# A change to a kernel

A Trainium2 kernel in raw Bass. Each change is traced through the code before it is run; then its result is given, and at the end why.

## The inputs

From the reference program:

~~~python
D_MODEL = 1024
BATCH = 1
SEQ = 1024
DEPTH = 1
CTX_LEN = 256
GRID_W = 64
DN_HEADS = 4
DN_DK = 128
DN_DV = 128
SSM_HEADS = 8
SSM_P = 64
SSM_N = 128
SSM_G = 2
CHUNK = 64
CONV_K = 3
N_EXPERTS = 16
EC_CAPACITY_FACTOR = 2
D_EXPERT = 512
EPS = 1e-6
DN_QK = DN_HEADS * DN_DK
DN_VW = DN_HEADS * DN_DV
SSM_DI = SSM_HEADS * SSM_P
SSM_BC = SSM_G * SSM_N
D_MIX = DN_VW + SSM_DI
CONV_SPLITS = (DN_QK, DN_QK, DN_VW, SSM_DI, SSM_BC, SSM_BC)
CONV_CH = sum(CONV_SPLITS)
REST_SPLITS = (DN_VW, SSM_DI, 2 * DN_HEADS, 2 * DN_HEADS, 2 * SSM_HEADS)
D_IN_PROJ = CONV_CH + sum(REST_SPLITS)
kernel_name = "hybrid_dit_deltanet_ssd_ecmoe"
_drawn_inputs = setup_inputs
def setup_inputs(seed: int = 0) -> dict:
    key = jax.random.key(seed)
    ks = jax.random.split(key, 24)
    f32 = jnp.float32
    def nrm(k, shape, scale):
        return jax.random.normal(k, shape, f32) * scale
    def a_log(k, shape):
        return jnp.log(jax.random.uniform(k, shape, f32, 1.0, 16.0))
    def dt_bias(k, shape):
        dt = jnp.exp(jax.random.uniform(k, shape, f32, float(np.log(1e-3)), float(np.log(1e-1))))
        return dt + jnp.log(-jnp.expm1(-dt))
    return {
        "x": nrm(ks[0], (BATCH, SEQ, D_MODEL), 1.0),
        "c": nrm(ks[1], (BATCH, D_MODEL), 1.0),
        "ctx": nrm(ks[2], (BATCH, CTX_LEN, D_MODEL), 1.0),
        "c_ctx": nrm(ks[3], (D_MODEL,), 1.0),
        "ada_w": nrm(ks[4], (DEPTH, D_MODEL, 6 * D_MODEL), 0.3 * D_MODEL ** -0.5),
        "ada_b": nrm(ks[5], (DEPTH, 6 * D_MODEL), 0.02),
        "norm_g": 1.0 + nrm(ks[6], (DEPTH, 4, D_MODEL), 0.1),
        "w_in": nrm(ks[7], (DEPTH, D_MODEL, D_IN_PROJ), D_MODEL ** -0.5),
        "conv_w": nrm(ks[8], (DEPTH, CONV_CH, CONV_K, CONV_K), 1.0 / CONV_K),
        "conv_b": nrm(ks[9], (DEPTH, CONV_CH), 0.02),
        "dn_A_log": a_log(ks[10], (DEPTH, 2, DN_HEADS)),
        "dn_dt_bias": dt_bias(ks[11], (DEPTH, 2, DN_HEADS)),
        "dn_norm_g": 1.0 + nrm(ks[12], (DEPTH, DN_DV), 0.1),
        "ssm_A_log": a_log(ks[13], (DEPTH, 2, SSM_HEADS)),
        "ssm_dt_bias": dt_bias(ks[14], (DEPTH, 2, SSM_HEADS)),
        "ssm_D": 1.0 + nrm(ks[15], (DEPTH, SSM_HEADS), 0.1),
        "ssm_norm_g": 1.0 + nrm(ks[16], (DEPTH, SSM_DI), 0.1),
        "w_out": nrm(ks[17], (DEPTH, D_MIX, D_MODEL), D_MIX ** -0.5),
        "router_w": nrm(ks[18], (DEPTH, D_MODEL, N_EXPERTS), D_MODEL ** -0.5),
        "exp_w_gate": nrm(ks[19], (DEPTH, N_EXPERTS, D_MODEL, D_EXPERT), D_MODEL ** -0.5),
        "exp_w_up": nrm(ks[20], (DEPTH, N_EXPERTS, D_MODEL, D_EXPERT), D_MODEL ** -0.5),
        "exp_w_down": nrm(ks[21], (DEPTH, N_EXPERTS, D_EXPERT, D_MODEL), D_EXPERT ** -0.5),
    }
def setup_inputs(seed=0):
    import zlib
    import numpy as np
    out = dict(_drawn_inputs(seed))
    spreads = {}
    factors = {'ctx': 31.077,
     'c_ctx': 33.638,
     'conv_b': 3.783,
     'dn_A_log': 3.173,
     'dn_norm_g': 3.249,
     'ssm_D': 30.134,
     'ssm_A_log': 3.371,
     'ssm_dt_bias': 2.968,
     'ssm_norm_g': 3.802}
    for name, (base, spread) in spreads.items():
        noise = np.random.default_rng([zlib.crc32(name.encode()), seed]).standard_normal(out[name].shape)
        drawn = base * np.exp(spread * noise) if base else spread * noise
        out[name] = jnp.asarray(drawn.astype(out[name].dtype))
    for name, factor in factors.items():
        out[name] = (out[name] * factor).astype(out[name].dtype)
    return out
~~~

## The kernel

This version passes the check below. Parts that the changes do not touch are left out, as marked.

~~~python
from contextlib import ExitStack
import concourse.bass as bass
from concourse import mybir
P = 128
F32 = mybir.dt.float32
U32 = mybir.dt.uint32
ALU = mybir.AluOpType
ACT = mybir.ActivationFunctionType
AX = mybir.AxisListType
EPS = 1e-6
NEG = -1.0e30
def hybrid_block(nc, x, c, ctx, c_ctx, ada_w, ada_b, norm_g, w_in, conv_w, conv_b, dn_A_log, dn_dt_bias,
                 dn_norm_g, ssm_A_log, ssm_dt_bias, ssm_D, ssm_norm_g, w_out, router_w,
                 exp_w_gate, exp_w_up, exp_w_down, out):
    T, D = x.shape[1:]
    TC = ctx.shape[1]
    DN_H, DK, SSM_H, SSM_P, SSM_G, GW = 4, 128, 8, 64, 2, 64
    KD = D // P
# ... lines 19 to 21 left out
    E_N, F = exp_w_gate.shape[1], exp_w_gate.shape[3]
# ... lines 23 to 35 left out
    BL = 32
    NB = P // BL
# ... lines 38 to 54 left out
    with ExitStack() as es:
# ... lines 56 to 58 left out
        def sem(name):
            if name not in sems:
                sems[name] = es.enter_context(nc.semaphore(name))
            return sems[name]
        ident = sb("ident", [P, P])
# ... lines 64 to 96 left out
        def take(n):
            at[0] += n
            assert at[0] <= AREA, at[0]
            return arena[:, at[0] - n:at[0]]
        kT = take(DN_H * TA).rearrange("p (h t) -> p h t", h=DN_H)
        qT = take(DN_H * T).rearrange("p (h t) -> p h t", h=DN_H)
        BT = take(SSM_G * TA).rearrange("p (h t) -> p h t", h=SSM_G)
# ... lines 104 to 159 left out
        ps = [es.enter_context(nc.psum_tensor(f"ps{i}", [P, 512], F32)) for i in range(8)]
# ... lines 161 to 241 left out
        def heads(ap, h=DN_H):
            return ap.rearrange("p (h n) -> p h n", h=h)
# ... lines 244 to 253 left out
        E, AT, Xd, Yd, W, Y, Q, kgT, qgT, QE, ktail, R, U, S = ([] for _ in range(14))
        E8, xdt, xw, hs, ost, XY = ([] for _ in range(6))
        for d in range(2):
            for lst in (W, Y, Q, kgT, qgT):
                lst.append(take(L4).rearrange("p (h n) -> p h n", h=DN_H))
            if d == 1:
                at[0] = W0 + KD * TA + KD * P
                for lst in (E, AT):
                    for _ in range(2):
# ... lines 263 to 273 left out
        for _ in range(2):
# ... lines 275 to 321 left out
        def pe_scan(pe):
            mm = nc.tensor.matmul
            def per_head(out, lhsT, rhs):
                for h in range(DN_H):
                    last = mm(out[:, h * P:(h + 1) * P], lhsT[:, h, :], rhs[:, h, :], start=True, stop=True)
# ... lines 327 to 356 left out
            def solve(step):
# ... lines 358 to 362 left out
                else:
                    rhs = heads(vtok[:, tile_of(step), :])
                per_head(bB[d], Y[d], rhs).then_inc(sem("s_xr"), 1)
            def outputs(step):
# ... lines 367 to 372 left out
                for h in range(DN_H):
                    o = bC[d][:, h * P:(h + 1) * P]
                    mm(o, qgT[d][:, h, :], S[d][:, h, :], start=True, stop=False)
                    last = mm(o, QE[d][:, h, :], U[d][:, h, :], start=False, stop=True)
# ... lines 377 to 382 left out
            def from_state(step):
# ... lines 384 to 387 left out
                for g in range(SSM_G):
                    last = mm(D_[:, g * 256:(g + 1) * 256], CT[:, g, cols(t)],
                              flat(hs[d][:, g * HPG:(g + 1) * HPG, :]), start=True, stop=True)
                last.then_inc(sem("s_fs"), 1)
            def from_chunk(step):
# ... lines 393 to 396 left out
                for h in range(SSM_H):
                    for half in (slice(0, P // 2), slice(P // 2, P)):
                        last = mm(D_[half, h * SSM_P:(h + 1) * SSM_P], E8[d][:, h, half], xdt[d][:, h, :],
                                  start=True, stop=True)
                last.then_inc(sem("s_fc"), 1)
            def to_state(step):
# ... lines 403 to 406 left out
                for g in range(SSM_G):
                    last = mm(D_[:, g * 256:(g + 1) * 256], Btok[:, t, g * P:(g + 1) * P],
# ... lines 409 to 440 left out
        def act_scan(act):
# ... lines 442 to 449 left out
            def scaled_x(step):
# ... lines 451 to 454 left out
                for h in range(SSM_H):
                    last = a(xdt[d][:, h, :], xtok[:, t, h * SSM_P:(h + 1) * SSM_P], ACT.Copy,
                             scale=sp[:, t, d, DN_H + h:DN_H + h + 1])
                last.then_inc(sem("s_xd"), 1)
            def tail_k(step):
# ... lines 460 to 462 left out
                for h in range(DN_H):
                    last = a(ktail[d][:, h, :], ktail[d][:, h, :], ACT.Copy, scale=wtail[:, t, d, h:h + 1])
                last.then_inc(sem("s_kt"), 1)
            def evac(src, dst, step, after, name):
                d, n = step
                act.wait_ge(sem(after[0]), after[1])
                a(flat(dst), src[:], ACT.Copy).then_inc(sem(name), 1)
            for s in range(-2, 2 * NS):
# ... lines 471 to 488 left out
                if lat(own):
# ... lines 490 to 493 left out
                    a(ost[d][:, 0:QK], bC[d][:], ACT.Copy).then_inc(sem("s_o"), 1)
# ... lines 495 to 502 left out
        def dve_scan(dve, link):
# ... lines 504 to 513 left out
            def block_p(step):
                d, n = step
                dve.wait_ge(sem("s_blk"), part(4, step, 2))
                v.tensor_tensor(Y[d], Yd[d], heads(bA[d][:]), ALU.subtract).then_inc(sem("s_py"), 1)
            def block_y(step):
                d, n = step
                dve.wait_ge(sem("s_blk"), part(4, step, 4))
                v.tensor_tensor(Y[d], Y[d], heads(bA[d][:]), ALU.add).then_inc(sem("s_py"), 1)
# ... lines 522 to 546 left out
            def y_off(step):
# ... lines 548 to 551 left out
                v.tensor_tensor(heads(ost[d][:, QK:QK + DI], SSM_H), heads(d_bank("yoff", step)[:], SSM_H),
# ... lines 553 to 592 left out
        def pool_scan(pool):
# ... lines 594 to 616 left out
            def tail_x(step):
# ... lines 618 to 621 left out
                p.tensor_tensor(xw[d], heads(xtok[:, t, :], SSM_H), bc(wtail[:, t, d, SM], SSM_P), ALU.mult)\
# ... lines 623 to 651 left out
        def sp_scan(sp_, last_in):
# ... lines 653 to 663 left out
            def load_at(step):
# ... lines 665 to 669 left out
                for b in range(NB - 1):
                    rows = slice(BL * (b + d), BL * (b + d + 1))
                    cc = slice(BL * (b + 1), P) if d == 0 else slice(0, BL * (b + 1))
                    sp_.dma_start(AT[d][rows, :, cc], kk[rows, :, cc]).then_inc(sem(f"ld_at{d}"), 16)
            def load_xy(step):
# ... lines 675 to 678 left out
                for dst, x_ in ((Xd[d], 0), (Yd[d], 1)):
                    xy = xy_dram[d, x_, t].rearrange("h b (j i) -> b j h i", i=BL)
                    for b in range(NB):
                        rows = slice(BL * b, BL * (b + 1))
# ... lines 683 to 722 left out
            for s in range(-2, 2 * NS):
# ... lines 724 to 726 left out
                if s < 0:
# ... lines 728 to 730 left out
                    continue
# ... lines 732 to 751 left out
        fb = [take(D) for _ in range(2)]
        bb = [take(D) for _ in range(2)]
        zb_ = [take(DI) for _ in range(2)]
        zt_ = [take(QK).rearrange("p (h n) -> p h n", h=DN_H) for _ in range(2)]
        xr = [take(D) for _ in range(2)]
        mixT = [take(D).rearrange("p (k n) -> p k n", k=KD) for _ in range(2)]
        h2 = [take(D) for _ in range(2)]
        h2T = [take(D).rearrange("p (k n) -> p k n", k=KD) for _ in range(2)]
        rowv = take(3 * D).rearrange("p (r n) -> p r n", r=3)
        assert at[0] <= XT0
        at[0] = W0
        wo = take(KD * D).rearrange("p (k n) -> p k n", k=KD)
        x2 = take(NL * D).rearrange("p (t n) -> p t n", t=NL)
        E2, TH = 2 * E_N, T // 2
        affT = take(TH)[0:E2, :]
        row5 = take(D)
        aff = take(NL * E_N).rearrange("p (t n) -> p t n", t=NL)
        sqj = take(D)
# ... lines 770 to 772 left out
        two = take(4 * E2).rearrange("p (r n) -> p r n", r=4)
        pick = take(2 * E_N).rearrange("p (r n) -> p r n", r=2)
        same = take(P)
        idxT = take(E_N).bitcast(U32)
        gateT = take(E_N)
# ... lines 778 to 783 stand in the diff
            wg = take(KD * F).rearrange("p (k n) -> p k n", k=KD)
            wu = take(KD * F).rearrange("p (k n) -> p k n", k=KD)
            wd = take(KF * D).rearrange("p (k n) -> p k n", k=KF)
# ... lines 787 to 793 stand in the diff
        assert at[0] <= W0 + KD * D
        gu_bank = (2, 6)
        LE = 2
        EL = E_N - LE
        yt = x2
        x2r, yr = (xs[EL % NX - 2], xs[EL % NX - 1]), (xs[EL % NX], xs[EL % NX + 1])
# ... lines 800 to 807 stand in the diff
        out_t = out.rearrange("a (t p) d -> (a t) p d", p=P)
        out_rows = out.rearrange("a t d -> (a t) d")
        ORD = [NL // 2 - 1 - t // 2 if t % 2 == 0 else NL // 2 + t // 2 for t in range(NL)]
        def scan_over(eng):
            eng.wait_ge(sem("y_zero"), 32 * NL)
            for d in range(2):
                eng.wait_ge(sem(f"st_o{d}"), 16 * NL)
        def sp_tail(sp_):
# ... lines 816 to 818 left out
            def load(t):
# ... lines 820 to 824 left out
                for dst, src in ((fb[s], scan_dram[0, o]), (bb[s], scan_dram[1, o]), (zb_[s], z_dram[o]),
                                 (zt_[s], zt_dram[:, :, cols(o)].rearrange("h e t -> e h t"))):
                    sp_.dma_start(dst, src).then_inc(sem(f"m_in{s}"), 16)
# ... lines 828 to 841 left out
            sp_.wait_ge(sem("mps"), NL)
            for i in range(2):
                sp_.wait_ge(sem(f"h2_out{i}"), 16 * NL // 2)
            def load_in(e):
                s = e % 2
# ... lines 847 to 863 stand in the diff
            sp_.wait_ge(sem("x2_out"), 16 * NL)
            for t in range(NL):
                sp_.dma_start(yt[:, t, :], y_t[t]).then_inc(sem(f"tile_in{t // 2}"), 16)
            sp_.wait_ge(sem("out"), 16 * NL)
            sp_.wait_ge(sem("out_rows"), 16 * LE)
        def pe_tail(pe):
            mm, tr = nc.tensor.matmul, nc.tensor.transpose
            scan_over(pe)
            for r in range(4):
# ... lines 873 to 876 left out
                for k in range(KD):
                    last = tr(ps[2 * (r % 2) + k // 4][:, (k % 4) * P:(k % 4 + 1) * P], rcol[:, r, k:k + 1].to_broadcast([P, P]),
                              ident[:])
                last.then_inc(sem("rowps"), 1)
            pe.wait_ge(sem("rowv"), 4)
            def back(t):
# ... lines 883 to 886 left out
                for k in range(KD):
                    last = tr(ps[6 + k // 4][:, (k % 4) * P:(k % 4 + 1) * P], h2[s][:, k * P:(k + 1) * P], ident[:])
                last.then_inc(sem("h2ps"), 1)
            def router(t):
# ... lines 891 to 894 left out
                for k in range(KD):
                    last = mm(ps[1][:, 0:E_N], h2T[s][:, k, :], rw[:, k, :], start=(k == 0), stop=(k == KD - 1))
                last.then_inc(sem("logit"), 1)
            for t in range(NL):
# ... lines 899 to 902 left out
                for k in range(KD):
                    last = tr(ps[k // 4][:, (k % 4) * P:(k % 4 + 1) * P], fb[s][:, k * P:(k + 1) * P], ident[:])
# ... lines 905 to 911 left out
                for h in range(2):
                    if t == 0:
                        pe.wait_ge(sem(f"wo_in{h}"), 16)
                    for k in range(KD):
                        last = mm(ps[2 + 2 * s + h][:], mixT[s][:, k, :], wo[:, k, h * 512:(h + 1) * 512],
# ... lines 917 to 924 left out
            for q in range(NL // 2):
                last = tr(ps[2][0:E2, cols(q)], aff[:, 2 * q:2 * q + 2, :].rearrange("p s n -> p (s n)"), ident[:])
            last.then_inc(sem("affps"), 1)
            pe.wait_ge(sem("route"), 3)
            for r, src in enumerate((topv, topf, topvr, topfr)):
                last = tr(ps[0][:, r * E2:(r + 1) * E2], src, ident[0:E2, 0:E2])
# ... lines 931 to 953 stand in the diff
                if e >= 1:
                    pe.wait_ge(sem("hidT"), e)
                for k in range(KF):
                    last = tr(ps[1][:, k * P:(k + 1) * P], hid[e % 2][:, k * P:(k + 1) * P], ident[:])
                last.then_inc(sem("hidps"), 1)
            def down(e):
                s = e % 2
                pe.wait_ge(sem("hidT"), e + 1)
                pe.wait_ge(sem(f"d_in{s}"), 16 * (e // 2 + 1))
                if e >= 1:
                    pe.wait_ge(sem("ye"), e)
                for h in range(2):
                    for k in range(KF):
# ... lines 967 to 979 stand in the diff
                    pe.wait_ge(sem("ye"), EL + 1)
                    for h in range(2):
                        last = mm(ps[gu_bank[EL % 2] + h][:], same, ye[EL % 2][:, h * 512:(h + 1) * 512], start=True, stop=True)
# ... lines 983 to 990 stand in the diff
            a = nc.scalar.activation
            scan_over(act)
            def sqrt_of(src, dst, n, name, c):
                a(dst, src, ACT.Sqrt, scale=1.0 / n, bias=eps1[:]).then_inc(sem(name), c)
            def front(t):
# ... lines 996 to 1007 left out
            def mix_t(t):
# ... lines 1009 to 1012 left out
                for k in range(4):
                    last = a(mixT[s][:, 4 + k, :], ps[1][:, k * P:(k + 1) * P], ACT.Copy,
                             scale=vcols[:, V_SG + k:V_SG + k + 1])
                last.then_inc(sem("mixT"), 1)
            def back_sum(t):
# ... lines 1018 to 1025 left out
                a(sm[s][:, 2:3], sm[s][:, 2:3], ACT.Sqrt, scale=1.0 / D, bias=eps1[:]).then_inc(sem("bsq"), 1)
            def back_x2(t):
                s = t % 2
                act.wait_ge(sem("x2"), t + 1)
                a(sqj[:, 0:D], x2[:, ORD[t], :], ACT.Square, accum_out=sm[s][:, 3:4]).then_inc(sem("bsq"), 1)
                act.wait_ge(sem("bsq"), 5 * t + 4)
                a(sm[s][:, 3:4], sm[s][:, 3:4], ACT.Sqrt, scale=1.0 / D, bias=eps1[:]).then_inc(sem("bsq"), 1)
            def h2_t(t):
# ... lines 1034 to 1037 left out
                for h in range(2):
                    last = a(h2T[s][:, 4 * h:4 * h + 4, :], heads(ps[6 + h][:]), ACT.Copy)
# ... lines 1040 to 1046 left out
                if t + 1 < NL:
                    front(t + 1)
                if 1 <= t <= NL:
                    back_sum(t - 1)
                    back_x2(t - 1)
            act.wait_ge(sem("route"), 1)
# ... lines 1053 to 1063 stand in the diff
                a(rstd[:, i:i + 1], ssq[:, i:i + 1], ACT.Sqrt, scale=1.0 / D, bias=eps1[:]).then_inc(sem("ysq"), 1)
# ... lines 1065 to 1072 stand in the diff
                        tile_root(t)
# ... lines 1074 to 1086 stand in the diff
                act.wait_ge(sem("rows"), i + 1)
                root_of(NL + i, yr[i])
        def dve_tail(dve, link):
            v = nc.vector
            scan_over(dve)
            m = mods[:, :, 0]
# ... lines 1093 to 1098 left out
            def front(t):
# ... lines 1100 to 1102 left out
                link(v.tensor_tensor(heads(bb[s][:, QK:D], SSM_H),
                                     xtok[:, ORD[t], :].rearrange("p (h n) -> p h n", h=SSM_H),
                                     bc(sbc[:, 48:56], SSM_P), ALU.mult))
                link(v.tensor_tensor(fb[s][:, QK:D], fb[s][:, QK:D], bb[s][:, QK:D], ALU.add))
                v.tensor_tensor(fb[s][:, QK:D], fb[s][:, QK:D], zb_[s], ALU.mult).then_inc(sem("merged"), 1)
            def front_r(t):
# ... lines 1109 to 1111 left out
                v.tensor_tensor(heads(fb[s][:, 0:QK]), heads(fb[s][:, 0:QK]), bc(rs[s][:, 0:DN_H], P), ALU.mult)
                v.tensor_tensor(heads(fb[s][:, QK:D], SSM_G), heads(fb[s][:, QK:D], SSM_G),
# ... lines 1114 to 1146 left out
            for r in range(4):
# ... lines 1148 to 1150 left out
                v.tensor_copy(dst[:, 512:D], ps[2 * (r % 2) + 1][:]).then_inc(sem("rowv"), 1)
# ... lines 1152 to 1190 left out
            v.tensor_copy(idxT, pick[:, 1]).then_inc(sem("route"), 1)
            v.tensor_tensor(gateT, va, vb, ALU.max).then_inc(sem("route"), 1)
            dve.wait_ge(sem("route"), 5)
            def scaled(i, src):
                dve.wait_ge(sem("ysq"), 2 * i + 2)
                link(v.reciprocal(rstd[:, i:i + 1], rstd[:, i:i + 1]))
# ... lines 1197 to 1208 stand in the diff
                if 1 <= e < E_N:
                    s = (e - 1) % 2
                    dve.wait_ge(sem("down"), e)
                    if e >= 3:
                        dve.wait_ge(sem("y_sc"), 16 * (e - 2))
                    v.tensor_scalar(ye[s][:, 0:512], ps[4][:], gateT[:, e - 1:e], None, ALU.mult)
                    v.tensor_scalar(ye[s][:, 512:D], ps[5][:], gateT[:, e - 1:e], None, ALU.mult).then_inc(sem("ye"), 1)
            dve.wait_ge(sem("ye"), E_N - 1)
            dve.wait_ge(sem(f"xs_in{EL % NX}"), 16 * (E_N // NX + 1))
            v.tensor_tensor(yr[0], yr[0], ye[EL % 2], ALU.add).then_inc(sem("rows"), 1)
            dve.wait_ge(sem("affps"), 4)
            dve.wait_ge(sem(f"xs_in{EL % NX + 1}"), 16 * (E_N // NX + 1))
            for h in range(2):
                hs_ = slice(h * 512, (h + 1) * 512)
                ins = v.tensor_tensor(yr[1][:, hs_], yr[1][:, hs_], ps[gu_bank[EL % 2] + h][:], ALU.add)
# ... lines 1224 to 1231 left out
            for i in range(LE):
                link(scaled(NL + i, yr[i]))
                dve.wait_ge(sem(f"xs_in{EL % NX - 2 + i}"), 16 * (E_N // NX + 1))
                v.tensor_tensor(yr[i], yr[i], x2r[i], ALU.add).then_inc(sem("fin"), 1)
        def pool_tail(pool):
# ... lines 1237 to 1245 left out
            pool.wait_ge(sem("y_zero"), 32 * NL)
            def gather(e):
                p.indirect_dma_start(xs[e % NX], None, h2_dram,
                                     bass.IndirectOffsetOnAxis(ap=idxT[:, e:e + 1], axis=0))\
                    .then_inc(sem(f"xs_in{e % NX}"), 16)
# ... lines 1251 to 1257 stand in the diff
                pool.wait_ge(sem("fin"), t + 1)
# ... lines 1259 to 1265 stand in the diff
                    for i in range(LE):
                        rows_in(x2r[i], out_rows, EL + i, EL % NX - 2 + i)
                pool.wait_ge(sem("ye"), e + 1)
                if e >= 1:
                    pool.wait_ge(sem("y_sc"), 16 * e)
# ... lines 1271 to 1273 left out
            for i in range(LE):
                rows_in(yr[i], y_dram, EL + i, EL % NX + i)
            for i in range(LE):
                pool.wait_ge(sem(f"xs_in{i}"), 16 * (E_N // NX + 1))
# ... lines 1278 to 1287 left out
        GRP = P // BL
# ... lines 1289 to 1302 left out
        def staged(job):
            n = [0, 0]
            for k, j in enumerate([j for m in range(NM + 1) for j in jobs[m] if j[0] in ("kk", "qk")]):
                if j == job:
                    return k % 2, n[k % 2]
                n[k % 2] += 16 * (1 + NB) if j[0] == "kk" else 16
# ... lines 1309 to 1314 left out
        def _(sp_):
# ... lines 1316 to 1319 left out
            for dst, src in small[N_VROWS:]:
                sp_.dma_start(dst, src).then_inc(sem("small_in"), 16)
            for t in range(NT):
                src = x_t[t] if t < NL else ctx_t[t - NL]
                sp_.dma_start(xall[:, t, :], src).then_inc(sem(f"tile_in{t // 2}"), 16)
# ... lines 1325 to 1331 left out
            def batch_loads():
                for i in range(2):
                    sp_.wait_ge(sem(f"stg_out{i}"), 16 * (1 + NB) * NT // 2)
                sp_.wait_ge(sem("g_out"), 80)
                bd = bd_dram.rearrange("w (d r) (b i) -> w d (r b) i", d=2, i=BL)
                R0 = NL * DN_H * NB
# ... lines 1338 to 1351 left out
            def tokens_out(j):
                m = BY_DVE[j]
                sp_.wait_ge(sem("tok_turned"), j + 1)
                for q in range(NB):
                    rows = slice(BL * q, BL * (q + 1))
                    sp_.dma_start(tok_dram[j, :, rows].rearrange("(b t) f -> t b f", t=BL),
                                  cacc[n_conv(m) % 2][rows, 0:TA].rearrange("t (b f) -> t b f", f=BL))\
                        .then_inc(sem(f"turned_out{j % 2}"), 16)
            def tokens_in(j):
                kind, i = tiles[BY_DVE[j]][1:3]
                sp_.wait_ge(sem(f"turned_out{j % 2}"), 16 * (DN_H // 2 + NB * (j // 2 + 1)))
                sp_.wait_ge(sem("xy_out"), 128)
                src = tok_dram[j].rearrange("(n p) c -> p n c", p=P)
                if kind == "v":
                    if j > 0:
                        sp_.wait_ge(sem("v_in"), 16 * j)
                    sp_.dma_start(vtok[:, :, i * P:(i + 1) * P], src).then_inc(sem("v_in"), 16)
                else:
                    sp_.dma_start(xtok[:, :, i * P:(i + 1) * P], src).then_inc(sem("loaded"), 16)
            for m in range(NM):
# ... lines 1372 to 1381 left out
                for kind, i, part in (jobs[mj] if mj >= 0 else []):
# ... lines 1383 to 1396 left out
                    elif kind == "kk":
# ... lines 1398 to 1400 left out
                        for b in range(NB):
                            rows = slice(BL * b, BL * (b + 1))
                            sp_.dma_start(kb_dram[i, :, b].rearrange("h (j i) -> j h i", i=BL),
                                          heads(stage[st])[rows, :, rows]).then_inc(sem(f"stg_out{st}"), 16)
# ... lines 1405 to 1422 left out
        def _(pool):
# ... lines 1424 to 1429 left out
            p.memset(ident[:], 0.0).then_inc(sem("c1"), 1)
# ... lines 1431 to 1435 left out
            p.affine_select(out=ident[:], in_=ident[:], compare_op=ALU.not_equal, fill=1.0,
# ... lines 1437 to 1468 left out
            upper, lower = [[-1, BL], [1, BL]], [[1, BL], [-1, BL]]
# ... lines 1470 to 1480 left out
        def _(pe):
            mm, tr = nc.tensor.matmul, nc.tensor.transpose
            pe.wait_ge(sem("c1"), 6)
            pe.wait_ge(sem("small_in"), 16 * len(small))
            nc.tensor.transpose(ps[0][:, 0:NV], vrows, ident[0:NV, 0:NV]).then_inc(sem("vT"), 1)
# ... lines 1486 to 1488 left out
            def mod_cols(rows, j0, j1, bank):
                pe.wait_ge(sem("vcols"), rows)
                for j in range(j0, j1):
                    last = mm(bank[:, 2 * j:2 * j + 2], mrow[:, j * P:(j + 1) * P], fold[:, 0:2], start=True, stop=True)
                last.then_inc(sem("vT"), 1)
            def ada(b):
# ... lines 1495 to 1497 left out
                for k in range(KD):
                    rows = slice(BL * (k % GRP), BL * (k % GRP + 1))
                    last = mm(ps[2 + b % 2][rows, :], spad[:, k, :], aring[b % 3][:, k, :], start=(k < GRP), stop=(k >= KD - GRP))
# ... lines 1501 to 1503 left out
            def x_turned(g):
                t0, nt = XG[g]
                pe.wait_ge(sem("xn"), t0 + nt)
                for k in range(KD):
# ... lines 1508 to 1512 left out
                    for i in range(nt):
                        last = tr(ps[XB[n % len(XB)]][:, i * P:(i + 1) * P], xall[:, t0 + i, k * P:(k + 1) * P], ident[:])
# ... lines 1515 to 1523 left out
            for k in range(KD):
# ... lines 1525 to 1528 left out
                for gi, (o, w) in enumerate(parts_of(0)):
                    last = mm(ps[gi][:, 0:w], wring[1][:, k, :], hT[:, k, o:o + w], start=(k == 0), stop=(k == KD - 1))
# ... lines 1531 to 1534 left out
            for bank, (o, w) in zip((ps[6], ps[7], ps[5][:, 256:512]), parts_of(0)):
                for k in range(KD):
                    rows = slice(BL * (k % GRP), BL * (k % GRP + 1))
                    last = mm(bank[rows, 0:w], wring[0][:, k, 0:NGATE], hT[:, k, o:o + w], start=(k < GRP), stop=(k >= KD - GRP))
            last.then_inc(sem("w_used"), 1)
            def do_jobs(m, which):
                for job in jobs[m][which]:
# ... lines 1542 to 1546 left out
                    if kind == "gates":
                        pe.wait_ge(sem("head_a"), 2 + 2 * KD + KD // 2 + 1)
                        for t in range(NT):
                            last = mm(bank[:, t * NGATE:(t + 1) * NGATE], graw[:, cols(t)], fold, start=True, stop=True)
                    elif kind == "sums":
                        pe.wait_ge(sem("g_dve"), 4)
                        pe.wait_ge(sem("c1"), N_C1)
                        for d in range(2):
                            mm(bank[:, d * NT * GD:(d + 1) * NT * GD], cum_mask[:, d, :], ga[:, :, d, :], start=True, stop=True)
                        last = mm(bank[:, 240:480], ones[:], ga[:].rearrange("p t d g -> p (t d g)"), start=True, stop=True)
                    elif kind == "grow" and i == 0:
                        pe.wait_ge(sem("g_act"), 5)
                        for k, src in enumerate((G, eG)):
                            for half in range(2):
                                last = tr(bank[0:NT * GD, (2 * k + half) * P:(2 * k + half + 1) * P],
                                          src[:, half * NT // 2:(half + 1) * NT // 2].rearrange("p t d g -> p (t d g)"),
                                          ident[:])
                    elif kind == "grow":
                        pe.wait_ge(sem("g_dve"), 11)
                        for w in range(2):
                            last = tr(bank[0:NT * 2 * DN_H, cols(w)], bd2[:, w].rearrange("p d t h -> p (d t h)"), ident[:])
                    elif kind == "kn":
                        src = (sqk, sqq)[i]
                        pe.wait_ge(sem("aux_used"), AUX[("ssq", (M_K3, M_Q3)[i], 0)] + 1)
                        for h in range(DN_H):
                            last = mm(bank[:, 0:P], src[:, cols(h)], ident[:], start=(h == 0), stop=(h == DN_H - 1))
                    elif kind == "ssq":
# ... lines 1574 to 1576 left out
                        for t in range(nt):
                            c, q = divmod(t, GRP)
                            at_ = PICK - (DN_H * c + tiles[i][2])
                            last = mm(bank[q * BL:(q + 1) * BL, 0:P], pickone[:, at_:at_ + BL], ctmp[:, cols(t)],
                                      start=(c == 0), stop=(t + GRP >= nt))
                    elif kind == "tok":
                        pe.wait_ge(sem("silu"), n_conv(i) + 1)
                        src = BT[:, tiles[i][2], :] if tiles[i][1] == "B" else ctmp
                        t0, nt = XG[part]
                        for q in range(nt):
                            last = tr(bank[:, cols(q)], src[:, cols(t0 + q)], ident[:])
                    elif kind == "ztok":
                        pe.wait_ge(sem("zact"), n_z(i) + 1)
                        for q in range(4):
                            last = tr(bank[:, cols(q)], zbuf[z_slot(i)][:, cols(4 * part + q)], ident[:])
                    elif kind == "ktok":
                        pe.wait_ge(sem("silu"), i + 1)
                        t0, nt = XG[part]
                        for q in range(nt):
                            last = tr(bank[:, cols(q)], kT[:, i, cols(t0 + q)], ident[:])
                    elif kind == "kk":
                        pe.wait_ge(sem("silu"), DN_H)
                        for h in range(DN_H):
                            last = mm(bank[:, cols(h)], kT[:, h, cols(i)], kT[:, h, cols(i)], start=True, stop=True)
                    elif kind == "qk":
                        pe.wait_ge(sem("silu"), n_conv(M_Q3) + 1)
                        for h in range(DN_H):
                            last = mm(bank[:, cols(h)], kT[:, h, cols(i)], qT[:, h, cols(i)], start=True, stop=True)
                    elif kind == "cb":
                        pe.wait_ge(sem("silu"), n_conv(M_Z0))
                        for q in range(2):
                            for g in range(SSM_G):
                                last = mm(bank[:, cols(2 * q + g)], BT[:, g, cols(2 * i + q)], CT[:, g, cols(2 * i + q)],
                                          start=True, stop=True)
                    elif kind == "late":
                        pe.wait_ge(sem("late"), NLB // 4 * (i + 1))
                        for q in range(8):
                            last = mm(bank[:, q:q + 1], lsum[(4 * i + q // 2) % 8][:, (q % 2) * P:(q % 2 + 1) * P], ones[:, 0:1],
# ... lines 1615 to 1618 left out
            for m in range(NM + 1):
                if 1 <= m < NM:
# ... lines 1621 to 1623 left out
                    for gi, (o, w) in enumerate(parts_of(m)):
                        for k in range(KD):
                            last = mm(ps[3 * (m % 2) + gi][:, 0:w], wring[(m + 1) % NW][:, k, :],
# ... lines 1627 to 1642 left out
        def _(act):
            a = nc.scalar.activation
            for dst, src in small[:N_VROWS]:
                act.dma_start(dst, src).then_inc(sem("small_in"), 16)
# ... lines 1647 to 1651 left out
            for t in range(NT):
# ... lines 1653 to 1656 left out
                nc.scalar.activation(rstd[:, t:t + 1], ssq[:, t:t + 1], ACT.Sqrt, scale=1.0 / D, bias=eps1[:])\
                    .then_inc(sem("rms"), 1)
            for g, (t0, nt) in list(enumerate(XG))[1:]:
                for k in range(KD):
                    n = g * KD + k
                    act.wait_ge(sem("vT"), 2 + n + 1)
                    a(hT[:, k, t0 * P:(t0 + nt) * P], ps[XB[n % len(XB)]][:, 0:nt * P], ACT.Copy).then_inc(sem("head_a"), 1)
# ... lines 1664 to 1684 left out
            def take_tile(m):
                if m < NM and is_conv(m):
# ... lines 1687 to 1692 left out
                    if tiles[m][3]:
                        a(cin_c[ci % 2][:, 1:1 + TC], ps[3 * (m % 2) + 2][:, 0:TC], ACT.Copy).then_inc(sem("cin_c"), 1)
                    for gi in range(2):
                        last = a(cin_l[ci % 2][:, 1 + 8 * gi:9 + 8 * gi, 1:1 + GW],
                                 ps[3 * (m % 2) + gi][:].rearrange("p (r c) -> p r c", c=GW), ACT.Copy)
# ... lines 1698 to 1714 left out
            def take_jobs(m):
                for job in jobs[m]:
# ... lines 1717 to 1720 left out
                    if kind == "gates":
                        last = a(gates[:], bank[:, 0:NT * NGATE].rearrange("p (t g) -> p t g", g=NGATE), ACT.Copy)
                    elif kind == "sums":
                        a(G[:], bank[:, 0:240].rearrange("p (d t g) -> p t d g", d=2, g=GD), ACT.Copy)
                        last = a(gb[:].rearrange("p t d g -> p (t d g)"), bank[:, 240:480], ACT.Copy)
                    elif kind == "grow" and i == 0:
                        last = a(gst, bank[0:NT * GD, :], ACT.Copy)
                    elif kind == "grow":
                        last = a(bst, bank[0:NT * 2 * DN_H, 0:2 * P], ACT.Copy)
                    elif kind == "kn":
# ... lines 1731 to 1735 left out
                        else:
                            last = a(epq.rearrange("p (c q) h -> p q c h", c=2), lat_, ACT.Copy)
                    elif kind == "tok":
# ... lines 1739 to 1742 left out
                        last = a(dst[:, t0:t0 + nt, tile_cols(i, P)],
                                 bank[:, 0:nt * P].rearrange("p (t c) -> p t c", c=P), ACT.Copy)
                    elif kind == "ztok":
# ... lines 1746 to 1749 left out
                        last = a(ztok[i == NM - 1][:, 4 * part:4 * part + 4, :], heads(bank[:]), ACT.Copy)
                    elif kind == "ssq":
                        if i == M_Q3 - DN_H + 1:
                            act.wait_ge(sem("turned_out0"), 32)
                        last = a(((sqk if tiles[i][1] == "k" else sqq))[:, tile_cols(i, P)], bank[:, 0:P], ACT.Copy)
                    elif kind == "ktok":
# ... lines 1756 to 1758 left out
                        last = a(kst[i % 2][:, t0:t0 + nt, :], bank[:, 0:nt * P].rearrange("p (t c) -> p t c", c=P), ACT.Copy)
                    elif kind in ("kk", "qk"):
# ... lines 1761 to 1763 left out
                        last = a(stage[st], bank[:], ACT.Copy)
                    elif kind == "cb":
                        last = a(BT[:, :, cols(2 * i, 2)].rearrange("p g (q n) -> p q g n", q=2),
                                 bank[:].rearrange("p (q g n) -> p q g n", q=2, g=SSM_G), ACT.Copy)
                    elif kind == "late":
                        last = a(mods[:, 2 * KD + 8 * i:2 * KD + 8 * (i + 1), 0], bank[:, 0:8], ACT.Copy)
# ... lines 1770 to 1781 left out
            for m in range(NM + 1):
# ... lines 1783 to 1785 left out
                if m >= 1 and is_conv(m - 1):
                    mm = m - 1
                    col, kind, i, has_ctx = tiles[mm]
                    w = TA if has_ctx else T
                    act.wait_ge(sem("conv"), n_conv(mm) + 1)
# ... lines 1791 to 1794 left out
                    ins = a(dst, cacc[n_conv(mm) % 2][:, 0:w], ACT.Silu, bias=bcol)
                    if kind in ("k", "q"):
                        ins.then_inc(sem("silu_kq"), 1)
                        act.wait_ge(sem("silu_kq"), n_kq(mm) + 1)
# ... lines 1799 to 1804 left out
                if m == 0:
                    act.wait_ge(sem("w_used"), 2)
                    for bank, (o, w) in zip((ps[6], ps[7], ps[5][:, 256:512]), parts_of(0)):
                        last = a(graw[:, o:o + w], bank[:, 0:w], ACT.Copy)
# ... lines 1809 to 1820 left out
        def _(dve):
# ... lines 1822 to 1919 left out
            def keys_scaled():
# ... lines 1921 to 1930 left out
                for d in range(2):
                    for w, src in enumerate((beta[:, :, d, :], G[:, :, d, 0:DN_H])):
                        v.tensor_copy(bd2[:, w, d], src).then_inc(sem("g_dve"), 1)
            dve.wait_ge(sem("taps_in"), 32)
            def conv(m):
# ... lines 1936 to 1944 left out
                if m - 2 in BY_DVE:
                    j = BY_DVE.index(m - 2)
                    dve.wait_ge(sem(f"turned_out{j % 2}"), 16 * (DN_H // 2 + NB * (j // 2 + 1)))
# ... lines 1948 to 2055 left out
~~~

## The check

Each version is built for the chip and then run in the instruction-level simulator with its race detector on. The run must end, and the outputs must be finite and agree with the reference within bounds. A version can fail by a data race, a semaphore race, a deadlock, NaN or inf, wrong values, a read of memory that it has not written, or a refusal by the build. The simulator fills memory that was never written with NaN and refuses most reads of bytes that still belong to an earlier tile.

## Change 1, to the kernel above

~~~diff
--- before.py
+++ after.py
@@ -778,6 +778,7 @@
         rcol = take(4 * KD).rearrange("p (r k) -> p r k", r=4)
         sq, rs, sm = ([take(8) for _ in range(2)] for _ in range(3))
         lmax = take(NL)
+        xt = [take(D) for _ in range(2)]
         at[0] = 0
         ew = []
         for _ in range(2):
@@ -787,7 +788,7 @@
             ew.append((wg, wu, wd))
         NX = 4
         xs = [take(D) for _ in range(NX)]
-        xsT = [take(D).rearrange("p (k n) -> p k n", k=KD) for _ in range(2)]
+        xsT = [take(D) for _ in range(2)]
         hid = [take(F) for _ in range(2)]
         hidT = [take(F).rearrange("p (k n) -> p k n", k=KF) for _ in range(2)]
         ye = [take(D) for _ in range(2)]
@@ -800,8 +801,8 @@
         assert NX == 4 and EL % NX == 2
         N_FIRST = 3
         wo_k = w_out.rearrange("a (k p) n -> (a p) k n", p=P)
-        wg_e = exp_w_gate.rearrange("a e (k p) n -> (a e) p k n", p=P)
-        wu_e = exp_w_up.rearrange("a e (k p) n -> (a e) p k n", p=P)
+        wg_e = exp_w_gate.rearrange("a e (r k i) n -> (a e) r i k n", r=NB, i=BL)
+        wu_e = exp_w_up.rearrange("a e (r k i) n -> (a e) r i k n", r=NB, i=BL)
         wd_e = exp_w_down.rearrange("a e (k p) n -> (a e) p k n", p=P)
         h2_t = h2_dram.rearrange("(t p) d -> t p d", p=P)
         y_t = y_dram.rearrange("(t p) d -> t p d", p=P)
@@ -847,17 +848,32 @@
                 for j, src in enumerate((wg_e, wu_e)):
                     if e >= 2:
                         sp_.wait_ge(sem("gu"), 2 * (e - 2) + j + 1)
-                    sp_.dma_start(ew[s][j], src[e]).then_inc(sem(f"gu_in{s}"), 16)
+                    for r in range(NB):
+                        sp_.dma_start(ew[s][j][r * BL:(r + 1) * BL], src[e, r]).then_inc(sem(f"gu_in{s}"), 16)
             def load_down(e):
                 if e >= 2:
                     sp_.wait_ge(sem("down"), e - 1)
                 sp_.dma_start(ew[e % 2][2], wd_e[e]).then_inc(sem(f"d_in{e % 2}"), 16)
+            def turned_in(e):
+                sp_.wait_ge(sem("xsps"), e + 1)
+                if e >= 2:
+                    sp_.wait_ge(sem("gu"), 2 * (e - 1))
+                for b in range(NB):
+                    for r in range(NB):
+                        sp_.dma_start(xsT[e % 2][r * BL:(r + 1) * BL, b * 256:(b + 1) * 256],
+                                      xt[e % 2][b * BL:(b + 1) * BL, r * 256:(r + 1) * 256]).then_inc(sem(f"xsT{e % 2}"), 16)
             load_in(0)
             for e in range(E_N):
                 if e == 0:
                     sp_.wait_ge(sem("logit"), NL)
                     sp_.wait_ge(sem("y_zero"), 32 * NL)
+                    load_in(1)
+                    load_down(0)
+                    turned_in(0)
+                    turned_in(1)
+                    continue
                 if e + 1 < E_N:
+                    turned_in(e + 1)
                     load_in(e + 1)
                 load_down(e)
             sp_.wait_ge(sem("y_sc"), 16 * EL)
@@ -931,23 +947,16 @@
             last.then_inc(sem("affps"), 1)
             pe.wait_ge(sem("route"), 5)
             tr(ps[1][:, 0:P], pick[:, 1, E_N - 1:E_N].to_broadcast([P, P]), ident[:]).then_inc(sem("affps"), 1)
-            def xs_half(e, h):
-                if h == 0:
-                    pe.wait_ge(sem(f"xs_in{e % NX}"), 16 * (e // NX + 1))
-                if 2 * e + h >= 1:
-                    pe.wait_ge(sem("xsT"), 2 * e + h)
-                for k in range(KD // 2):
-                    last = tr(ps[0][:, k * P:(k + 1) * P], xs[e % NX][:, (4 * h + k) * P:(4 * h + k + 1) * P], ident[:])
-                last.then_inc(sem("xsps"), 1)
             def gate_up(e, j):
                 s = e % 2
                 if j == 0:
-                    pe.wait_ge(sem("xsT"), 2 * e + 2)
-                    pe.wait_ge(sem(f"gu_in{s}"), 32 * (e // 2 + 1))
+                    pe.wait_ge(sem(f"xsT{s}"), 16 * NB * NB * (e // 2 + 1))
+                    pe.wait_ge(sem(f"gu_in{s}"), 32 * NB * (e // 2 + 1))
                     if e >= 2:
                         pe.wait_ge(sem("hid"), e - 1)
                 for k in range(KD):
-                    last = mm(ps[gu_bank[s] + j][:], xsT[s][:, k, :], ew[s][j][:, k, :], start=(k == 0), stop=(k == KD - 1))
+                    turned = xsT[s][:, k::KD]
+                    last = mm(ps[gu_bank[s] + j][:], turned, ew[s][j][:, k, :], start=(k == 0), stop=(k == KD - 1))
                 last.then_inc(sem("gu"), 1)
             def hid_transposed(e):
                 pe.wait_ge(sem("hid"), e + 1)
@@ -967,13 +976,9 @@
                         last = mm(ps[4 + h][:], hidT[s][:, k, :], ew[s][2][:, k, h * 512:(h + 1) * 512],
                                   start=(k == 0), stop=(k == KF - 1))
                 last.then_inc(sem("down"), 1)
-            xs_half(0, 0)
-            xs_half(0, 1)
             for e in range(-1, E_N):
                 if e + 1 < E_N:
                     gate_up(e + 1, 0)
-                if e + 2 < E_N:
-                    xs_half(e + 2, 0)
                 if e >= 0:
                     hid_transposed(e)
                 if e == E_N - 1:
@@ -983,8 +988,6 @@
                     last.then_inc(sem("affps"), 1)
                 if e + 1 < E_N:
                     gate_up(e + 1, 1)
-                if e + 2 < E_N:
-                    xs_half(e + 2, 1)
                 if e >= 0:
                     down(e)
         def act_tail(act):
@@ -1053,11 +1056,6 @@
             a(aff, aff, ACT.Exp).then_inc(sem("lexp"), 1)
             act.wait_ge(sem("affps"), 1)
             a(affT, ps[2][0:E2, :], ACT.Copy).then_inc(sem("lexp"), 1)
-            def xs_copy(e, h):
-                act.wait_ge(sem("xsps"), 2 * e + h + 1)
-                if e >= 2 and h == 0:
-                    act.wait_ge(sem("gu"), 2 * e - 2)
-                a(xsT[e % 2][:, 4 * h:4 * h + 4, :], heads(ps[0][:]), ACT.Copy).then_inc(sem("xsT"), 1)
             def root_of(i, src):
                 a(sqj, src, ACT.Square, accum_out=ssq[:, i:i + 1]).then_inc(sem("ysq"), 1)
                 act.wait_ge(sem("ysq"), 2 * i + 1)
@@ -1065,8 +1063,6 @@
             def tile_root(t):
                 act.wait_ge(sem(f"tile_in{t // 2}"), 64)
                 root_of(t, yt[:, t, :])
-            xs_copy(0, 0)
-            xs_copy(0, 1)
             for e in range(E_N + 1):
                 if e == E_N:
                     for t in range(N_FIRST):
@@ -1074,13 +1070,9 @@
                 if e < E_N:
                     act.wait_ge(sem("gu"), 2 * e + 1)
                     a(hid[e % 2], ps[gu_bank[e % 2]][:], ACT.Silu).then_inc(sem("sg"), 1)
-                if e + 1 < E_N:
-                    xs_copy(e + 1, 0)
                 if e >= 1:
                     act.wait_ge(sem("hidps"), e)
                     a(hidT[(e - 1) % 2], heads(ps[1][:]), ACT.Copy).then_inc(sem("hidT"), 1)
-                if e + 1 < E_N:
-                    xs_copy(e + 1, 1)
             for t in range(N_FIRST, NL):
                 tile_root(t)
             for i in range(LE):
@@ -1197,12 +1189,22 @@
                 return v.scalar_tensor_tensor(src, src, rstd[:, i:i + 1], row5, ALU.mult, ALU.mult)
             dve.wait_ge(sem("affps"), 3)
             v.tensor_scalar(same, ps[1][:, 0:P], pick[:, 1, EL:EL + 1], None, ALU.is_equal)
+            def rows_turned(e):
+                dve.wait_ge(sem(f"xs_in{e % NX}"), 16 * (e // NX + 1))
+                if e >= 2:
+                    dve.wait_ge(sem(f"xsT{e % 2}"), 16 * NB * NB * (e // 2))
+                v.transpose(xt[e % 2].rearrange("p (r j k) -> p r k j", r=NB, k=KD),
+                            xs[e % NX].rearrange("p (r k j) -> p r k j", r=NB, k=KD)).then_inc(sem("xsps"), 1)
+            rows_turned(0)
+            rows_turned(1)
             for e in range(E_N + 1):
                 if e < E_N:
                     s = e % 2
                     dve.wait_ge(sem("sg"), e + 1)
                     dve.wait_ge(sem("gu"), 2 * e + 2)
                     v.tensor_tensor(hid[s], hid[s], ps[gu_bank[s] + 1][:], ALU.mult).then_inc(sem("hid"), 1)
+                if e + 2 < E_N:
+                    rows_turned(e + 2)
                 if e == E_N - 1:
                     for t in range(N_FIRST):
                         scaled(t, yt[:, t, :]).then_inc(sem("fin"), 1)
@@ -1251,7 +1253,7 @@
             for e in range(NX):
                 gather(e)
             def rows_in(dst, src, e, k):
-                pool.wait_ge(sem("xsps"), 2 * (E_N - NX + k + 1))
+                pool.wait_ge(sem("xsps"), E_N - NX + k + 1)
                 p.indirect_dma_start(dst, None, src, bass.IndirectOffsetOnAxis(ap=idxT[:, e:e + 1], axis=0))\
                     .then_inc(sem(f"xs_in{k}"), 16)
             def added(t):
@@ -1259,7 +1261,7 @@
                 pool.dma_start(out_t[t], yt[:, t, :], accum_op=ALU.add).then_inc(sem("out"), 16)
             for e in range(EL):
                 if 1 <= e <= E_N - NX:
-                    pool.wait_ge(sem("xsps"), 2 * e)
+                    pool.wait_ge(sem("xsps"), e)
                     gather(e + NX - 1)
                 if e == EL - 1:
                     pool.wait_ge(sem("x2_out"), 16 * NL)
~~~

### Trace

**Step 1. The hunks in order.**
- `xt`: two `[P, 1024]` arena buffers after `lmax`, 2048 floats per partition.
- `xsT`: same size, no longer split by k.
- `wg_e`, `wu_e`: rows split `(r k i)`, r = 4, k = 8, i = 32.
- `load_in`: four DMAs per matrix on `gu_in{s}`. New `turned_in(e)`: 16 block DMAs from `xt` to `xsT`, on `xsT0`/`xsT1`. The SP loop has a special first trip.
- PE: `xs_half` and its ps[0] use go; `gate_up` waits on new counts and reads `xsT[s][:, k::KD]`.
- ACT: `xs_copy` goes.
- DVE: `rows_turned(e)` added, incrementing `xsps` once per expert.
- Pool: `xsps` thresholds change from 2 per expert to 1.

**Step 2. Space and the overlay.** `xsT` keeps 1024 floats per buffer, so `assert at[0] <= W0 + KD * D` sees the same sum. `xt` adds 8 KiB against `AREA`, whose value and the full prior total are left out, so the total cannot be formed; this stays a residual risk. For old users of those bytes, the first `xt` write comes after `scan_over(dve)` and after `xs_in0`, hence after routing. Every buffer visibly taken since `at[0] = W0` lies below it.

**Step 3. Is the index map right?** The input view of `xs` has column r·256 + k·32 + j; the output view of `xt` has column r·256 + j·8 + k. The Trainium skill's VectorE page says a DVE transpose works on independent 32×32 blocks and stays within them. Block (b, r, k) therefore gives xt[32b+j, r·256+8i+k] = xs[32b+i, r·256+32k+j].
The DMA copies partitions 32b.. and columns r·256.. to partitions 32r.. and columns b·256... So xsT[32r+j, 256b+8i+k] = xs[32b+i, r·256+32k+j]. With m = 32b+i, that column is 8m+k.
`xsT[s][:, k::KD]` picks columns 8m+k, m = 0..127. At k = 7 the last is 1023, so the count is 128 for every k. Contraction partition 32r+j at step k carries feature r·256+32k+j.
The weight side has `ew[s][j][r * BL:(r + 1) * BL]` from `src[e, r]`, which is [i, k, n]. Partition 32r+i, slot k holds row r·256+32k+i. Both operands name the same feature, and eight k by 128 partitions cover all 1024 once. Values agree.

**Step 4. Operand legality.** `v.transpose` takes SBUF to SBUF, 128 partitions, both views [128, 4, 8, 32], with partitions from dim 0 alone. Three free dims fit the 4-D layout. The output has innermost step 8; the Trainium skill states no limit for that on a DVE transpose to SBUF. A block-transposed `cacc` in `tokens_out` suggests the same instruction runs elsewhere on fp32, though that line is left out. It has one SBUF input, so the two-input hang does not arise. The weights operand steps 8 elements along a partition, an ordinary free step. DMA sides match: [32, 256] to [32, 256], and [32, 8, 512] to [32, 8, 512], each a plain partition range.

**Step 5. Counts.** `load_in` posts 2·4·16 = 128 per expert; `gate_up` waits `32 * NB * (e // 2 + 1)` = 128, 128, 256, ..., 1024 at e = 15. `turned_in` posts 16·16 = 256; the wait is `16 * NB * NB * (e // 2 + 1)` = 256 at e = 0, 2048 at e = 15. Both demand the full sum of issued DMAs, so partial DMA completions cannot satisfy them. Could an e+2 increment help meet e's wait? `turned_in(e+2)` needs `gu` ≥ 2(e+1), which comes after `gate_up(e)` passed its wait. `load_in(e+2)` needs `gu` ≥ 2e+1, also after it. DVE's wait in `rows_turned(2)` is on 256, and the next increments need `xsps` ≥ 3, which that very instruction gives.

**Step 6. Reuse of buffers.**
- `xt[e%2]`: `rows_turned(2)` waits `xsT0` ≥ 256, so all 16 reads of expert 0 landed. At e = 15 it waits `xsT1` ≥ 1792 = 7·256, expert 13's.
- `xsT[e%2]`: `turned_in(e)` waits `gu` ≥ 2(e−1), the second half of `gate_up(e-2)`. At e = 2 this is 2.
- `xs`: Pool trip e gathers e+3 into slot (e−1)%4 after `xsps` ≥ e, so `rows_turned(e-1)` finished reading. `rows_in` with k = 0..3 waits 13..16, meaning experts 12..15, the last users of slots 0..3.

**Step 7. Waits lost with the removed blocks.** Did `xsT` from ACT protect ps[2] for `gate_up(0, 0)`? ACT's `a(affT, ps[2][0:E2, :], ...)` feeds the routing, whose `idxT` feeds the gathers, then `xs_in0`, `rows_turned(0)`, `xsps`, `turned_in(0)`, `xsT0`, PE. The intermediate routing waits are partly left out, but PE itself waits `route` ≥ 5 too. ps[6] was last read by `h2_t`, before the logits and routing. ps[1] is read for `same` before DVE's first `hid`, and `hid_transposed(0)` waits `hid` ≥ 1. ACT's `hid[e%2]` rewrite is still covered by the `hidps` wait of trip e−1. `hidT` rewrites follow `hidps` ≥ e, issued on PE after `down(e-2)`, and PE matmuls finish in order.

**Step 8. First SP write of `xsT`.** The bytes may overlay merge buffers. SP has waited `mps`, `h2_out` and `logit`, and `xsps` ≥ 1 stands behind the routing, so earlier readers are done.

**Step 9. Deadlock by hand.** Start: SP issues `load_in(0)`, `load_in(1)`, `load_down(0)`, then waits `xsps` 1 and 2. DVE gives both before its loop, needing only gathers 0 and 1, which Pool issues without `xsps`. PE then runs `gate_up(0)`.
Middle, DVE e = 5: `rows_turned(7)` needs gather 7 and `turned_in(5)`. Gather 7 is Pool trip 4, after `ye` ≥ 4, produced in DVE trip 4. `turned_in(5)` is SP trip 4, needing `xsps` 6 (DVE trip 3) and `gu` 8; the `hid(5)` just computed already implies it. SP's `load_down(4)` waits `down` ≥ 3, behind nothing later.
End: DVE trip 13 does `rows_turned(15)`, needing gather 15, Pool trip 12, after `ye` ≥ 12. SP trip 14 issues `turned_in(15)` with `gu` ≥ 28. Trip 15 only loads `wd`. Pool's trip 13 `rows_in` waits `xsps` 13 and 14, given in DVE trips 10 and 11. No cycle closes.

**Step 10. Weighing.** No certain fault appears. The riskiest new access is the DVE rewrite of `xt` under block DMAs, closed by `dve.wait_ge(sem(f"xsT{e % 2}"), 16 * NB * NB * (e // 2))`. What remains is the unseen `AREA` margin for 8 KiB and the builder's view of the four-dim transpose. The forecast is that the version passes.

Verdict before the run: it passes the check (chance of passing: 80 in 100).

### Result

The version passed the check. It also gave the right result on a Trainium2 chip.

## Why change 1 passed

A near version failed with a semaphore race:

~~~text
SemaphoreRace: PE (I-5004) waits for semaphore $177 xsT >= 256, which can be met by SP (I-867) (incremented it to 16), SP (I-868) (incremented it to 32), SP (I-869) (incremented it to 48), SP (I-870) (incremented it to 64), SP (I-871) (incremented it to 80), SP (I-872) (incremented it to 96), SP (I-873) (incremented it to 112), SP (I-874) (incremented it to 128), SP (I-875) (incremented it to 144), SP (I-876) (incremented it to 160), SP (I-877) (incremented it to 176), SP (I-878) (incremented it to 192), SP (I-879) (incremented it to 208), SP (I-880) (incremented it to 224), SP (I-881) (incremented it to 240), SP (I-882) (incremented it to 256) and also by SP (I-870) (incremented it to 64),  [cut]
~~~

From that version to this one:

~~~diff
--- before.py
+++ after.py
@@ -862,5 +862,5 @@
                     for r in range(NB):
                         sp_.dma_start(xsT[e % 2][r * BL:(r + 1) * BL, b * 256:(b + 1) * 256],
-                                      xt[e % 2][b * BL:(b + 1) * BL, r * 256:(r + 1) * 256]).then_inc(sem("xsT"), 16)
+                                      xt[e % 2][b * BL:(b + 1) * BL, r * 256:(r + 1) * 256]).then_inc(sem(f"xsT{e % 2}"), 16)
             load_in(0)
             for e in range(E_N):
@@ -951,5 +951,5 @@
                 s = e % 2
                 if j == 0:
-                    pe.wait_ge(sem("xsT"), 16 * NB * NB * (e + 1))
+                    pe.wait_ge(sem(f"xsT{s}"), 16 * NB * NB * (e // 2 + 1))
                     pe.wait_ge(sem(f"gu_in{s}"), 32 * NB * (e // 2 + 1))
                     if e >= 2:
@@ -1193,5 +1193,5 @@
                 dve.wait_ge(sem(f"xs_in{e % NX}"), 16 * (e // NX + 1))
                 if e >= 2:
-                    dve.wait_ge(sem("xsT"), 16 * NB * NB * (e - 1))
+                    dve.wait_ge(sem(f"xsT{e % 2}"), 16 * NB * NB * (e // 2))
                 v.transpose(xt[e % 2].rearrange("p (r j k) -> p r k j", r=NB, k=KD),
                             xs[e % NX].rearrange("p (r k j) -> p r k j", r=NB, k=KD)).then_inc(sem("xsps"), 1)
~~~

The weakest place is `turned_in(0)` and `turned_in(1)`, which SP issues back to back. The second waits only for `xsps` ≥ 2, which DVE gives without waiting for expert 0's block DMAs to land. So 32 DMAs can be in flight, 256 increments per expert.

What keeps it right is `.then_inc(sem(f"xsT{e % 2}"), 16)` with `pe.wait_ge(sem(f"xsT{s}"), 16 * NB * NB * (e // 2 + 1))`. Expert 1 counts on `xsT1`. Expert 2 reaches `xsT0` only after `sp_.wait_ge(sem("gu"), 2 * (e - 1))`, i.e. `gu` ≥ 2, which PE gives after passing its first `xsT0` wait. DVE's reuse of `xt` waits on the same per-slot counts.

The near version had one `xsT`. Its message shows PE's wait for 256 met by I-867 to I-882, the 16 DMAs of one expert (likely expert 0), "and also by" a second set, whose only printed entry is I-870 at 64, as in the first set; the rest is cut. By the code, the only other increments that can arrive before that wait are those of `turned_in(1)`, since `turned_in(2)` needs `gu` ≥ 2.

The rule is in the Trainium skill's DMA page: two DMAs in flight on one semaphore can fill each other's count, so one semaphore per in-flight slot. The simulator's race detector reports such a wait when an increment that it did not count is ordered neither after the wait nor after the increments that it counted.

The trace in hindsight. Step 5 decided it: it asked whether a later expert's increments could help meet an earlier wait. It closed this with `gu` ≥ 2(e+1) for `turned_in(e+2)`, which recounts correctly. It did not spell out that expert e+1 is harmless only because it counts on the other semaphore.

Recounted: 256 and 2048 on `xsT{s}`, 128 and 1024 on `gu_in{s}`, 1792 for `rows_turned(15)`, `xsps` 13 and 14 in DVE trips 10 and 11.

Step 2 left the `AREA` margin open and step 4 the strided output of `v.transpose`; the pass settles both, and the chip run the index map of step 3. Step 4's remark on `cacc` and the routing chain in step 7 rested on left-out lines.

To carry over. When a copy becomes several DMAs for two alternating buffers, check whether both buffers' DMAs can be in flight together; if so, and a wait is to count one slot's DMAs without the other's, each slot needs its own semaphore, and the slot's next increments must follow either the wait on its previous ones or those previous increments themselves.
